# A change to a kernel

A Trainium2 kernel in raw Bass. Each change is traced through the code before it is run; then its result is given, and at the end why.

## The inputs

From the reference program:

~~~python
D_MODEL = 1024
BATCH = 1
SEQ = 1024
DEPTH = 1
DEC_BATCH = 8
DEC_SEQ = 8
PAST_LEN = 4096
PAGE_SIZE = 128
A_HEADS = 6
A_HEAD_DIM = 64
A_WIDTH = A_HEADS * A_HEAD_DIM
DECAY_LORA = 64
ICLR_LORA = 64
GATE_LORA = 128
A_COLS = 3 * A_WIDTH + DECAY_LORA + ICLR_LORA + GATE_LORA
B_HEADS = 6
B_NOPE_DIM = 64
B_ROPE_DIM = 32
B_V_DIM = 64
B_WIDTH = B_HEADS * B_V_DIM
KV_RANK = 256
ROPE_BASE = 10000.0
B_COLS = B_HEADS * (B_NOPE_DIM + B_ROPE_DIM) + KV_RANK + B_ROPE_DIM
Q_BLOCK = 128
C_GROUPS = 4
C_GROUP_DIM = 64
C_WIDTH = C_GROUPS * C_GROUP_DIM
POOL_WINDOWS = (2, 4, 8, 16)
POOL_PREFIX = 15
IN_COLS = A_COLS + B_COLS + C_WIDTH
D_FF = 2816
CONV_WIDTH = 3
NORM_EPS = 1e-6
GN_EPS = A_HEAD_DIM * 1e-5
kernel_name = 'hymba_rwkv7_mla_pool_convglu_step'
~~~

The reference program's inputs, by name, type and shape:

~~~text
x_prompt: float32 [1, 1024, 1024]
x_sample: float32 [8, 8, 1024]
cache_kv_latent: float32 [1, 320, 128, 256]
cache_k_rope: float32 [1, 320, 128, 32]
page_table: int32 [8, 32]
state_wkv: float32 [1, 8, 6, 64, 64]
state_shift: float32 [1, 8, 1408]
state_pool: float32 [1, 8, 15, 256]
state_conv: float32 [1, 8, 2, 2816]
norm_mix_g: float32 [1, 1024]
w_in: float32 [1, 1024, 2528]
mu_shift: float32 [1, 1408]
decay_w0: float32 [1, 384]
decay_w2: float32 [1, 64, 384]
iclr_a0: float32 [1, 384]
iclr_a2: float32 [1, 64, 384]
gate_g2: float32 [1, 128, 384]
k_k: float32 [1, 384]
k_a: float32 [1, 384]
r_k: float32 [1, 6, 64]
lnx_w: float32 [1, 384]
lnx_b: float32 [1, 384]
kv_norm_g: float32 [1, 256]
w_uk: float32 [1, 256, 6, 64]
w_uv: float32 [1, 256, 6, 64]
pool_w: float32 [1, 4, 64, 64]
pool_scale: float32 [1, 256]
w_out: float32 [1, 1024, 1024]
norm_ffn_g: float32 [1, 1024]
w_up: float32 [1, 1024, 5632]
conv_w: float32 [1, 3, 2816]
conv_b: float32 [1, 2816]
w_down: float32 [1, 2816, 1024]
norm_final_g: float32 [1024]
~~~

## The kernel

This version passes the check below. Parts that the changes do not touch are left out, as marked.

~~~python
from contextlib import ExitStack
import numpy as np
import concourse.bass as bass
from concourse import mybir
ALU = mybir.AluOpType
ACT = mybir.ActivationFunctionType
AX_X = mybir.AxisListType.X
AX_XY = mybir.AxisListType.XY
F32 = mybir.dt.float32
F32R = mybir.dt.float32r
I32 = mybir.dt.int32
P = 128
# ... lines 13 to 20 left out
TPAD = TT * P
# ... lines 22 to 51 left out
for _name, _n in (("ident", P), ("ones", P), ("head_ones", P), ("rot", P), ("keep_p", P), ("keep_s", P),
# ... lines 53 to 57 left out
def constants():
# ... lines 59 to 66 left out
    put("head_ones", s // HD == t // HD)
# ... lines 68 to 109 left out
def build(nc, I, outs, upto="all"):
# ... lines 111 to 113 left out
    with ctx:
# ... lines 115 to 132 left out
        PS = [banks8[:, 512 * i:512 * (i + 1)] for i in range(8)]
# ... lines 134 to 154 left out
        mixT = actA[:, :].rearrange("p (k t) -> p k t", k=KD)
# ... lines 156 to 166 left out
        def C(name):
            return con[:, CONST[name][0]:CONST[name][0] + CONST[name][1]]
        ident, ones = C("ident"), C("ones")
# ... lines 170 to 422 left out
        with nc.Block() as block:
# ... lines 424 to 494 left out
            def _(dve):
# ... lines 496 to 530 left out
                def differences(m):
                    u = pl[:, m]
                    for r, src in ((0, sumA), (HD, sumB)):
                        rows = slice(r, r + HD)
                        link(dve.tensor_tensor(src[rows, PRE:PRE + 16], src[rows, PRE:PRE + 16],
                                               C("inv_cnt")[rows, 16 * m:16 * m + 16], ALU.mult))
                        for part in range(2):
# ... lines 538 to 540 left out
                            link(dve.scalar_tensor_tensor(out=x, in0=w, scalar=C("inv_w")[rows, m:m + 1], in1=x,
# ... lines 542 to 581 left out
        with nc.Block() as block:
# ... lines 583 to 610 left out
            def _(act):
# ... lines 612 to 620 left out
                for m in range(2):
                    for c, (t0, n) in enumerate(CH):
                        act.wait_ge(pool_mm, 3 * m + c + 1)
                        nc.scalar.activation(mixT[:, 6 + m, t0:t0 + n], PS[(3, 0)[m] + c][:, 0:n], ACT.Copy,
# ... lines 625 to 668 left out
            def _(pe):
# ... lines 670 to 692 left out
                def turn_halves(jobs):
                    for j in jobs:
# ... lines 695 to 701 left out
                        pe.matmul(PS[3 + j % 3][0:m, 0:n], C("rot")[0:m, 0:m], rp[0:m, a, t0:t0 + n], start=True,
# ... lines 703 to 826 left out
        with nc.Block() as block:
# ... lines 828 to 847 left out
            def _(pool):
# ... lines 849 to 851 left out
                for r in range(4):
                    rows = slice(32 * r, 32 * r + 32)
                    nc.gpsimd.tensor_scalar(row_at[rows], pages[rows].rearrange("p (b g r) -> p b g r", b=NB, r=4)[:, :, :, r],
                                            32.0, C("page_row")[rows], ALU.mult, ALU.add).then_inc(s_ra, 1)
                    old = pages[rows].rearrange("p (f x g r) -> p f x g r", f=2, x=NX, r=4)[:, :, :, :, r]
                    nc.gpsimd.tensor_scalar(rope_part[0][rows], old[:, 0], C("rope_of")[rows, 0:1],
                                            C("rope_row")[rows], ALU.mult, ALU.add).then_inc(s_rb, 1)
                    nc.gpsimd.tensor_scalar(rope_part[1][rows], old[:, 1], C("rope_of")[rows, 1:2], None, ALU.mult
# ... lines 860 to 957 left out
            def _(dve):
                def softmax_max(it):
# ... lines 960 to 964 left out
                    dve.tensor_tensor(own, own, C("causal"), ALU.add).then_inc(sc_masked, 1)
# ... lines 966 to 989 left out
                def write_out(q):
# ... lines 991 to 997 left out
                    dve.tensor_tensor(mixT[:, 3 + m, i * P:(i + 1) * P], out[:, 0:P], spread, ALU.mult
# ... lines 999 to 1181 left out
        with nc.Block() as block:
# ... lines 1183 to 1332 left out
            def _(dve):
# ... lines 1334 to 1406 left out
                    if s >= 1:
                        add_part(s - 1)
                    if s == 1:
                        dve.wait_ge(p_rt, 1)
                        dve.reciprocal(norms[0:96], norms[0:96]).then_inc(p_rr, 1)
                add_part(NSTEP - 1)
                dve.wait_ge(y_mm, 1)
                for h in range(H):
                    r = HD * (h % 2)
                    dve.tensor_copy(mixT[r:r + HD, 3 + h // 2, SEQ:T],
                                    PS[h % 2][r:r + HD, (h // 2) * NS:(h // 2 + 1) * NS])
            @block.scalar
            def _(act):
                def new_token_exps():
                    act.wait_ge(h_run, 1)
                    for x in range(NX):
                        nc.scalar.activation(pr[:, x * NS:(x + 1) * NS].rearrange("p (q c) -> p q c", q=2),
                                             new_scores[:, x], ACT.Exp, bias=run[:, x, 0:1],
                                             accum_out=sums[:, x, 0:1]).then_inc(h_exp, 1)
                    act.wait_ge(h_t, 1)
                    nc.scalar.copy(prT[0:NS, 0:NX * P], PS[6][0:NS]).then_inc(h_cp, 1)
                def exps(s):
                    x, g = steps[s]
                    act.wait_ge(ds_run, s + 1)
                    if s >= 1:
                        act.wait_ge(dp_t, s)
                    dst = pr.rearrange("p (j q c) -> p q j c", q=4, c=32)
                    src = scores_of(s).rearrange("p q (j c) -> p q j c", c=32)
                    nc.scalar.activation(dst, src, ACT.Exp, bias=run[:, x, g + 1:g + 2],
                                         accum_out=sums[:, x, g + 1:g + 2]).then_inc(dp_exp, 1)
                    nc.scalar.activation(fade[:, x, g + 1:g + 2], run[:, x, g:g + 1], ACT.Exp,
                                         bias=run[:, x, g + 1:g + 2], scale=-1.0).then_inc(dp_fade, 1)
                def copy_weights(s):
                    act.wait_ge(dp_t, s + 1)
                    if s == 0:
                        act.wait_ge(h_o, NX)
                    if s >= 1:
                        act.wait_ge(do_mm, parts_done(s - 1))
                    nc.scalar.copy(prT, banks8[:, 4 * 512:6 * 512]).then_inc(dp_cp, 1)
                def copy_joined(x):
                    act.wait_ge(j_t, x + 1)
                    for k in range(2):
                        ins = nc.scalar.copy(o_t[:, k, x * P:(x + 1) * P], PS[5][:, k * P:(k + 1) * P])
                    ins.then_inc(j_cp, 1)
                for m in range(3):
                    nc.scalar.activation(key_sq[m], sT[:, 3 + m], ACT.Square, scale=vec("k_k", m)).then_inc(p_kk, 1)
                act.wait_ge(p_rn0, 1)
                nc.scalar.activation(norms[0:96], norms[0:96], ACT.Sqrt).then_inc(p_rt, 1)
                nc.scalar.activation(sT[0:64, 9], sT[0:64, 9], ACT.Tanh)
                new_token_exps()
                for s in range(NSTEP):
                    x, g = steps[s]
                    if g == 1 and x >= 1:
                        copy_joined(x - 1)
                    exps(s)
                    copy_weights(s)
                copy_joined(NX - 1)
        if upto == "decode":
            return
        new_stage()
        cw = Carve()
        AR = cw.take(3 * TT * 2 * P).rearrange("p (m i w t) -> p m i w t", m=3, i=TT, w=2)
        loop_base = cw.at
        fresh, lg = (cw.take(TPAD) for _ in range(2))
        assert cw.at <= NORMS
        cw = Carve(NORMS + 384)
        cum, dec, icl, kkn = (cw.take(TPAD) for _ in range(4))
        k2 = res[:, 6 * TPAD:7 * TPAD]
        prod, di = wring[:, 1248:1248 + TPAD], wring[:, 1248 + TPAD:1248 + 2 * TPAD]
        nch = SEQ // CHUNK
        dc = piece(3 * (nch + NB)).rearrange("p (m c) -> p m c", m=3)
        tch = [(c * 384, 384) for c in range(3)]
        def tiles3(ap):
            return ap.rearrange("p (i t) -> p i t", t=P)
        (s_fr, n_mm, z_mm, p_tw, p_dve, p_ex, p_go, b_mm, b_cp) = (
            sem("fresh_in"), sem("key_norms_spread"), sem("lora_products"), sem("gates_tanh"), sem("operand_steps"), sem("decays_exp"),
            sem("operands_done"), sem("bonus_summed"), sem("bonus_written"))
        p_prod, p_ch, p_t1, p_k2, p_kk2, p_pool = (
            sem("bonus_product"), sem("operand_chain"), sem("decay_gates"), sem("key_gates"), sem("keys_gated"),
            sem("operands_of_gpsimd"))
# ... lines 1487 to 1492 stand in the diff
            def _(sp):
                sp.dma_start(fresh, I["c_fresh"]).then_inc(s_fr, 16)
            @block.scalar
            def _(act):
                def lora(m, w, dst):
                    for c, (t0, n) in enumerate(tch):
                        act.wait_ge(z_mm, 6 * m + 3 * w + c + 1)
                        nc.scalar.activation(dst[:, t0:t0 + n], PS[3 * w + c][:, 0:n], ACT.Tanh, scale=0.5,
                                             bias=halves[:, 3 * w + m:3 * w + m + 1]).then_inc(p_tw, 1)
                def decay_gates(m):
                    x = lgs[m % 2]
                    if m >= 2:
                        act.wait_ge(p_dve, m - 1)
                    lora(m, 0, x)
                    act.wait_ge(p_tw, 6 * m + 3)
                    nc.scalar.activation(x, x, ACT.Identity, bias=ones[:, 0:1]).then_inc(p_t1, 1)
                def key_gates(m):
                    if m >= 2:
                        act.wait_ge(p_go, m - 1)
                    lora(m, 1, icls[m % 2])
                    act.wait_ge(p_tw, 6 * m + 6)
                    nc.scalar.activation(k2s[m % 2], icls[m % 2], ACT.Identity, scale=halves[:, 6 + m:7 + m],
                                         bias=halves[:, 9 + m:10 + m]).then_inc(p_k2, 1)
                def decays(m):
                    if m >= 2:
                        act.wait_ge(p_go, m - 1)
                        act.wait_ge(p_pool, m - 1)
                    act.wait_ge(p_dve, m + 1)
                    nc.scalar.activation(decs[m % 2], cums[m % 2], ACT.Exp, scale=DECAY / 2).then_inc(p_ex, 1)
                    nc.scalar.activation(dis[m % 2], cums[m % 2], ACT.Exp, scale=-DECAY / 2).then_inc(p_ex, 1)
                decay_gates(0)
                for m in range(3):
                    key_gates(m)
                    decays(m)
                    if m < 2:
                        decay_gates(m + 1)
            @block.gpsimd
            def _(pool):
                for m in range(3):
                    pool.wait_ge(p_ex, 2 * m + 1)
                    nc.gpsimd.tensor_tensor(AR[:, m, :, 1], tiles3(sT[:, m]), tiles3(decs[m % 2]), ALU.mult
                                            ).then_inc(p_pool, 1)
            @block.tensor
            def _(pe):
                def gates(m, w):
                    rows = slice(64 * w, 64 * w + 64)
                    for c, (t0, n) in enumerate(tch):
                        if m >= 1:
                            pe.wait_ge(p_tw, 6 * (m - 1) + 3 * w + c + 1)
                        if (m, w, c) == (0, 1, 2):
# ... lines 1543 to 1548 stand in the diff
                    for c, (t0, n) in enumerate(tch):
                        if m >= 1:
                            pe.wait_ge(p_tw, 6 * m + c + 1)
                        rows = slice(32 * c, 32 * c + 32)
                        pe.matmul(spread_bank(m, c)[:, 0:n], heads_in[rows, m, 32:], norms[rows, 0:n], start=True,
# ... lines 1554 to 1564 stand in the diff
                gates(0, 0)
                norms_spread(0)
                for m, w in ((0, 1), (1, 0), (1, 1)):
                    gates(m, w)
                for m in range(3):
                    pe.wait_ge(p_prod, m + 1)
                    bonus_sums(m, 0)
                    bonus_sums(m, 1)
                    if m < 2:
                        norms_spread(m + 1)
                    bonus_sums(m, 2)
                    if m == 0:
                        gates(2, 0)
                        gates(2, 1)
            @block.vector
            def _(dve):
                link = chain(dve, p_ch)
                def of_chunks(ap, w):
                    return ap.rearrange("p (c t) -> p c t", t=w)
                def scan(m):
                    dve.wait_ge(p_t1, m + 1)
                    if m >= 2:
                        dve.wait_ge(p_ex, 2 * (m - 1))
                    dve.tensor_tensor_scan(cums[m % 2], fresh, lgs[m % 2], 0.0, ALU.mult, ALU.add).then_inc(p_dve, 1)
# ... lines 1589 to 1594 stand in the diff
                    dve.wait_ge(b_cp, 6 * m + 3)
                def bonus_product(m):
                    k2 = k2s[m % 2]
                    dve.wait_ge(p_k2, m + 1)
                    dve.tensor_tensor(k2, k2, sT[:, 3 + m], ALU.mult).then_inc(p_kk2, 1)
                    dve.wait_ge(p_kk2, m + 1)
                    if m >= 1:
                        dve.wait_ge(b_mm, 3 * m)
                    dve.scalar_tensor_tensor(out=prod, in0=sT[:, m], scalar=vec("r_k", m), in1=k2, op0=ALU.mult,
                                             op1=ALU.mult).then_inc(p_prod, 1)
                def erase_keys(m):
                    dec = decs[m % 2]
                    dve.wait_ge(p_ex, 2 * m + 1)
                    dve.tensor_copy(dc[:, m, 0:nch], dec[:, CHUNK - 1:SEQ:CHUNK])
                    dve.tensor_copy(dc[:, m, nch:], dec[:, SEQ + TS - 1:T:TS])
                    x = AR[:, m, 0:TT - 1, 0].rearrange("p i (c t) -> p i c t", t=CHUNK)
                    y, d = (z[:, 0:SEQ].rearrange("p (i c t) -> p i c t", i=TT - 1, t=CHUNK) for z in (kkn, dec))
                    for c in range(2):
                        dve.scalar_tensor_tensor(out=x[:, :, c, 1:], in0=y[:, :, c, 1:], scalar=-1.0,
                                                 in1=d[:, :, c, :CHUNK - 1], op0=ALU.mult, op1=ALU.mult)
                    dve.tensor_scalar(x[:, :, :, 0], y[:, :, :, 0], -1.0, None, ALU.mult)
                    x = of_chunks(AR[:, m, TT - 1, 0], TS)
                    y, d = (of_chunks(z[:, SEQ:TPAD], TS) for z in (kkn, dec))
                    dve.scalar_tensor_tensor(out=x[:, :, 1:], in0=y[:, :, 1:], scalar=-1.0, in1=d[:, :, :TS - 1],
                                             op0=ALU.mult, op1=ALU.mult)
                    dve.tensor_scalar(x[:, :, 0], y[:, :, 0], -1.0, None, ALU.mult)
                def write_keys(m):
                    dve.wait_ge(p_ex, 2 * m + 2)
                    dve.tensor_tensor(sT[:, 3 + m], k2s[m % 2], dis[m % 2], ALU.mult)
                    dve.wait_ge(p_pool, m + 1)
                    dve.scalar_tensor_tensor(out=sT[:, m], in0=icls[m % 2], scalar=0.5, in1=dis[m % 2], op0=ALU.mult,
                                             op1=ALU.mult).then_inc(p_go, 1)
# ... lines 1627 to 1633 stand in the diff
                    keys_normed(m)
                    if m == 0:
                        scan(0)
                    bonus_product(m)
                    link(dve.scalar_tensor_tensor(out=icls[m % 2], in0=icls[m % 2], scalar=1.0, in1=kkn, op0=ALU.add,
                                                  op1=ALU.mult))
                    erase_keys(m)
                    if m < 2:
                        scan(m + 1)
                    write_keys(m)
                    bonus(m)
                dve.wait_ge(p_go, 3)
        if upto == "operands":
            return
        new_stage()
        at3 = [0]
        def rr(n):
            at3[0] += n
            assert at3[0] <= KD * T
            return res[:, at3[0] - n:at3[0]]
        class Strand:
            def __init__(self, take):
                def heads(w):
                    return take(H * w).rearrange("p (h w) -> p h w", h=H)
                self.nat_b, self.nat_k, self.nat_v = (take(AW) for _ in range(3))
                self.am, self.oq, self.mp, self.wu = (heads(P) for _ in range(4))
                self.nd, self.ndt, self.n2, self.n2t = (heads(HD) for _ in range(4))
                self.t, self.off, self.tt, self.u = (heads(HD) for _ in range(4))
                self.n4, self.n4t, self.n8t = self.nd, self.ndt, self.n2
                self.rt, self.gts = (take(2 * 3 * HD).rearrange("p (c m t) -> p c m t", c=2, m=3) for _ in range(2))
        cw = Carve(loop_base)
        strands = [Strand(rr), Strand(cw.take)]
        states = sT[:, 9, 0:768].rearrange("p (s m v) -> p s m v", s=4, m=3)
        NPT_ = TT - 1
        def opening(i):
            return [(i, "nat", 3), (i, "NQ", 0)]
        def levels(i):
            if i == NPT_:
                return [[(i, "MP", 0), (i, "P2", 0)], [(i, "T2", 0), (i, "P4", 0), (i, "MV", 0)],
                        [(i, "nat", 0), (i, "T4", 0)], [(i, "nat", 1)], [(i, "nat", 2)],
                        [(i, "AP", 0), (i, "AP", 1)], [(i, "RT", 0)]]
            return [[(i, "MP", 0), (i, "P2", 0)],
                    [(i, "T2", 0), (i, "P4", 0), (i, "MV", 0)],
                    [(i, "T4", 0), (i, "P8", 0)], [(i, "T8", 0), (i, "nat", 0)], [(i, "YT", 0)],
                    [(i, "H1", 0), (i, "nat", 1)], [(i, "H2", 0), (i, "nat", 2)], [(i, "H3", 0)],
                    [(i, "AP", 0), (i, "AP", 1)], [(i, "RT", 0), (i, "G", 0)]]
        def joins(i):
            return [(i, "YV", 0), (i, "HS", 0)]
        prompt_ops = opening(0) + opening(1)
        for a in range(0, NPT_, 2):
            b = a + 1
            for of_a, of_b in zip(levels(a), levels(b)):
                both = of_a + of_b
                prompt_ops += [o for o in both if o[1] != "nat"] + [o for o in both if o[1] == "nat"]
            following = opening(a + 2)
            prompt_ops += joins(a) + [(a, "CH", 0)] + joins(b) + [(a, "S", 0), (a, "S", 1), (a, "CH", 1)]
            prompt_ops += following[:2] + [(b, "CH", 0)] + following[2:] + [(b, "S", 0), (b, "S", 1), (b, "CH", 1)]
            if b + 2 < NPT_:
                prompt_ops += opening(b + 2)
        sample_ops = [o for level in levels(NPT_) for o in level]
        all_ops = prompt_ops + sample_ops
        number = {o: n for n, o in enumerate(all_ops)}
        def op(i, what, k=0):
            return number[i, what, k]
        ON_DVE = {"NQ", "MP", "T2", "T4", "T8", "H1", "H2", "H3", "RT", "G", "CH"}
        IN_PLACE = {"CH": "HS", "S": "YV"}
        TWO_BANKS = {"NQ", "MP", "RT", "G", "HS", "YV"}
        def by_dve(n):
            _, what, k = all_ops[n]
            return what in ON_DVE or (what, k) == ("AP", 0)
        def turned_after(i):
            return ("NQ", "P2", "P4", "T8") if i < NPT_ else ("NQ", "P2", "T4")
        turn_number = {}
        for i, what, _ in all_ops:
            if what in turned_after(i):
                turn_number[i, what] = len(turn_number)
        def by_act(n):
            return not by_dve(n) and all_ops[n][1] not in IN_PLACE.values()
        dve_before, act_before = [0], [0]
        for n in range(len(all_ops)):
# ... lines 1714 to 1744 left out
        eye2 = C("eye2")
# ... lines 1746 to 1875 left out
        def take_dve(dve, ops):
            def of_parity(ap, f):
                return ap.rearrange("p (m f) w -> p m f w", f=2)[:, :, f, :]
            def mask(name, w):
                return C(name).unsqueeze(1).broadcast_to([P, 3, w])
# ... lines 1881 to 1987 left out
        of_sequence = C("seq_of")[0:NS, :].unsqueeze(1).unsqueeze(3).broadcast_to([NS, 2, NB, HD])
# ... lines 1989 to 2153 left out
        with nc.Block() as block:
# ... lines 2155 to 2238 left out
            def _(dve):
# ... lines 2240 to 2248 left out
                def gate(j):
# ... lines 2250 to 2253 left out
                    dve.tensor_tensor(mixT[:, m, t0:t0 + n], PS[5 + j % 3][:, 0:n], yout[j % 6][:, 0:n], ALU.mult
# ... lines 2255 to 2266 left out
            def _(pool):
                for j, (m, c) in enumerate(jobs):
# ... lines 2269 to 2271 left out
                    nc.gpsimd.tensor_tensor(o[:, 0:n], o[:, 0:n], mixT[:, m, t0:t0 + n], ALU.add
# ... lines 2273 to 2356 left out
        with nc.Block() as block:
# ... lines 2358 to 2547 left out
            def _(act):
# ... lines 2549 to 2553 left out
                for c, k in parts:
                    t0, n = CH[c]
                    nc.scalar.copy(mx2[0][:, k, t0:t0 + n], mixT[:, k, t0:t0 + n]).then_inc(x_hi, 1)
# ... lines 2557 to 2607 left out
            def _(dve):
# ... lines 2609 to 2664 left out
                for j, (c, k) in enumerate(parts):
                    t0, n = CH[c]
                    dve.wait_ge(x_hi, j + 1)
                    dve.tensor_tensor(mx2[1][:, k, t0:t0 + n], mixT[:, k, t0:t0 + n],
# ... lines 2669 to 2762 left out
~~~

## The check

Each version is built for the chip and then run in the instruction-level simulator with its race detector on. The run must end, and the outputs must be finite and agree with the reference within bounds. A version can fail by a data race, a semaphore race, a deadlock, NaN or inf, wrong values, a read of memory that it has not written, or a refusal by the build. The simulator fills memory that was never written with NaN and refuses most reads of bytes that still belong to an earlier tile.

## Change 1, to the kernel above

~~~diff
--- before.py
+++ after.py
@@ -1487,6 +1487,8 @@
         lgs, cums, decs, icls, k2s, dis = ([x, res[:, n * TPAD:(n + 1) * TPAD]]
                                            for n, x in enumerate((lg, cum, dec, icl, k2, di)))
         with nc.Block() as block:
+            def bonus_bank(c):
+                return PS[(6, 7, 3)[c]]
             def spread_bank(m, c):
                 return PS[(6, 7, 5)[c] if m == 0 else c]
             @block.sync
@@ -1543,6 +1545,8 @@
                             pe.wait_ge(b_cp, 3)
                         if (m, w) == (2, 0):
                             pe.wait_ge(b_cp, 6 + c + 1)
+                        if (m, w, c) == (2, 1, 0):
+                            pe.wait_ge(b_cp, 6)
                         pe.matmul(PS[3 * w + c][:, 0:n], w2[rows, m * P:(m + 1) * P], sT[rows, 9, t0:t0 + n],
                                   start=True, stop=True).then_inc(z_mm, 1)
                 def norms_spread(m):
@@ -1554,11 +1558,13 @@
                                   stop=True).then_inc(n_mm, 1)
                 def bonus_sums(m, c):
                     t0, n = CH[c]
-                    if m == 0 or c == 2:
-                        pe.wait_ge(b_cp, 6 * m + 4 if c == 2 else c + 1)
+                    if c == 2:
+                        pe.wait_ge(p_tw, 6 * min(m + 1, 2) + 4)
+                        if m >= 1:
+                            pe.wait_ge(b_cp, 6 * m)
                     else:
-                        pe.wait_ge(b_cp, 6 * m)
-                    pe.matmul(PS[6 + c % 2][:, 0:n], C("head_ones"), prod[:, t0:t0 + n], start=True,
+                        pe.wait_ge(b_cp, 6 * m if m else c + 1)
+                    pe.matmul(bonus_bank(c)[:, 0:n], C("head_ones"), prod[:, t0:t0 + n], start=True,
                               stop=True).then_inc(b_mm, 1)
                 pe.wait_ge(s_w2, 48)
                 pe.wait_ge(s_hd, 16)
@@ -1589,6 +1595,8 @@
                 def keys_normed(m):
                     for c, (t0, n) in enumerate(tch):
                         dve.wait_ge(n_mm, 3 * m + c + 1)
+                        if m >= 1 and c == 0:
+                            dve.wait_ge(b_cp, 6 * m - 2)
                         dve.scalar_tensor_tensor(out=kkn[:, t0:t0 + n], in0=sT[:, 3 + m, t0:t0 + n],
                                                  scalar=vec("k_k", m), in1=spread_bank(m, c)[:, 0:n],
                                                  op0=ALU.mult, op1=ALU.mult).then_inc(b_cp, 1)
@@ -1627,7 +1635,7 @@
                 def bonus(m):
                     for c, (t0, n) in enumerate(CH):
                         dve.wait_ge(b_mm, 3 * m + c + 1)
-                        dve.tensor_tensor(mixT[:, m, t0:t0 + n], PS[6 + c % 2][:, 0:n],
+                        dve.tensor_tensor(mixT[:, m, t0:t0 + n], bonus_bank(c)[:, 0:n],
                                           sT[:, 6 + m, t0:t0 + n], ALU.mult).then_inc(b_cp, 1)
                 dve.wait_ge(s_fr, 16)
                 for m in range(3):
~~~

### Trace

1. The hunks in order.
 - Hunk 1 adds `bonus_bank(c)`, giving PSUM banks 6, 7, 3 for c = 0, 1, 2. The old code used 6, 7, 6.
 - Hunk 2 adds `pe.wait_ge(b_cp, 6)` before the bank-3 matmul of `gates(2, 1)`.
 - Hunk 3 rewrites the waits of `bonus_sums`. For c = 2 it takes `p_tw` at 6·min(m+1, 2)+4, plus `b_cp` 6m when m ≥ 1. Its destination moves to `bonus_bank(c)`.
 - Hunk 4 adds a DVE wait `b_cp >= 6m-2` at c = 0 of `keys_normed`, for m ≥ 1.
 - Hunk 5 makes `bonus(m)` read `bonus_bank(c)`.

2. Counter tables.
 - ACT alone increments `p_tw` in these lines. Its order is `decay_gates(0)`, `key_gates(0)`, `decays(0)`, `decay_gates(1)`, and so on, so `lora(m, w)` chunk c is count 6m+3w+c+1. `key_gates(1)` gives 10, 11, 12. `decay_gates(2)` gives 13 to 15. `key_gates(2)` gives 16 to 18.
 - DVE alone increments `b_cp`. `keys_normed(0)` gives 1–3, `bonus(0)` 4–6, `keys_normed(1)` 7–9, `bonus(1)` 10–12, `keys_normed(2)` 13–15, `bonus(2)` 16–18.
 - PE increments `b_mm` three times per m. No count has a second engine behind it, and each rises in that engine's program order.

3. PE order and banks: `gates(0,0)` on 0, 1, 2; `norms_spread(0)` on 6, 7, 5; `gates(0,1)` on 3, 4, 5; `gates(1,0)` on 0, 1, 2; `gates(1,1)` on 3, 4, 5. Then for m = 0: bonus on 6 and 7, `norms_spread(1)` on 0, 1, 2, bonus on 3, `gates(2,0)` on 0, 1, 2, `gates(2,1)` on 3, 4, 5. For m = 1: bonus on 6 and 7, `norms_spread(2)` on 0, 1, 2, bonus on 3. For m = 2: bonus on 6, 7, 3.

4. Does `bonus_sums(0, 2)` overwrite bank 3 while ACT still reads it? The last contents are `gates(1, 1)` chunk 0. ACT reads them in `lora(1, 1)`, whose activation carries count 6+3+0+1 = 10. The new wait is 6·min(1, 2)+4 = 10. The increment sits on the reading activation, and the Trainium skill's PSUM page says an engine-attached update fires on completion. The ACT read is therefore over, and later ACT chunks read banks 4 and 5.

5. Does `gates(2, 1)` chunk 0 overwrite the bonus sum before DVE takes it? `bonus(0)` at c = 2 reads bank 3 and raises `b_cp` to 6. The added wait asks for exactly 6. The condition `(m, w, c) == (2, 1, 0)` selects `PS[3 * 1 + 0]`, which is bank 3. `gates(2, 0)` already waited for 7, 8 and 9, so the order was present twice.

6. Middle trip, `bonus_sums(1, 2)`: it waits for `p_tw` 16 and `b_cp` 6. Bank 3 holds `gates(2, 1)` chunk 0, read by ACT at count 12+3+0+1 = 16. The earlier DVE reader ended at `b_cp` 6. Last trip, `bonus_sums(2, 2)`: min(3, 2) = 2 gives 16 again, already met, since no `gates(3, …)` exists. The previous reader of bank 3 is `bonus(1)` c = 2 at `b_cp` 12, and 6·2 = 12 is awaited. Both trips are closed.

7. Banks 6 and 7. At m = 0, `6 * m if m else c + 1` gives 1 and 2, the `keys_normed(0)` reads of banks 6 and 7. At m = 1 it gives 6, at m = 2 it gives 12: all of the previous `bonus`. The values are the old ones. Bank 6 no longer has a second sum inside a trip, so dropping `6m+4` removes no needed PSUM order. `bonus(m)` waits for `b_mm` 3m+c+1 and reads through the same bank function that PE wrote.

8. Can the new `p_tw` waits close a cycle?
 - m = 0, count 10: ACT must pass `decays(0)`, needing `p_dve` 1 from `scan(0)`. DVE issues this before `bonus_product(0)`, and its own wait is only for `p_t1` 1. `key_gates(1)` has no `p_go` wait and needs `z_mm` 10, already issued by PE in `gates(1, 1)`. It arrives.
 - m = 1, count 16: `decays(1)` needs `p_dve` 2, which is `scan(1)` in DVE trip 0. `decay_gates(2)` needs `z_mm` 13–15, from `gates(2, 0)`. `key_gates(2)` needs `p_go` 1, from `write_keys(0)`, and `z_mm` 16 from `gates(2, 1)`. PE issues both gates before the m = 1 bonus.
 - The gates themselves need `b_cp` 7–9, from `keys_normed(1)`. That needs `n_mm` 4–6 from `norms_spread(1)`, which stands ahead of them on PE. `bonus(0)` needs `b_mm` 3, also ahead. No loop back to PE remains.

9. DVE trip 1 up to `bonus(1)`: `bonus_product(1)` waits for `p_k2` 2 and `b_mm` 3. `scan(2)` needs `p_t1` 3 and `p_ex` 2. `write_keys(1)` needs `p_ex` 4 and `p_pool` 2. ACT's matching steps come before or beside count 16 and do not wait for `bonus(1)`. DVE trip 2 needs `b_mm` 6, whose last part needs count 16, traced above.

10. What did the removed `b_cp >= 6m+4` on PE also order? Formerly DVE's wait for `b_mm` 3m+3 implied that `bonus(m)` c = 0, and the DVE work before it, had completed. The Trainium skill's VectorE page warns that DRAIN does not make a same-engine read-after-write safe, so lost indirect orders matter. The next DVE work is `keys_normed(m+1)`, which rewrites `kkn`, read by `erase_keys(m)`. The added wait at trip m+1 is 6(m+1)-2 = 6m+4: 4 for trip 1 and 10 for trip 2, the same count. It stands before the first write of `kkn`. DVE raises that count itself earlier, so it cannot block.

11. Does anything between `bonus` c = 0 and that wait depend on the lost order? Chunks 1 and 2 write disjoint `mixT` columns, reading `sT[:, 6 + m]` and their own banks. After them come only the `n_mm` and new waits. Later operations, such as `bonus_product(m+1)`, stand behind `b_cp` 6(m+1)+3, which covers all earlier DVE work in queue order.

12. `prod` reuse: `bonus_product(m)` still waits for `b_mm` 3m, which counts the c = 2 matmul as well, so moving that matmul's bank leaves this guard intact. The matmul reads `prod` after `p_prod` m+1. Each destination stays within one bank, and PE writes and DVE reads of PSUM are legal. After the last trip DVE still waits for `p_go` 3. The following stage's bank uses are partly left out, but each `bonus` chunk still counts on `b_mm`.

13. Weighing: no fault is found. The riskiest new access is PE's write of bank 3 in `bonus_sums(m, 2)`, between ACT's gate reads and the next gate matmul. It is closed by `pe.wait_ge(p_tw, 6 * min(m + 1, 2) + 4)` and, on the far side, `pe.wait_ge(b_cp, 6)`. The indirect order lost on DVE is restored by the `6 * m - 2` wait. The forecast is that the version passes.

Verdict before the run: it passes the check (chance of passing: 93 in 100).

### Result

The version passed the check.

## Why change 1 passed

A near version failed with a data race:

~~~text
RaceCondition: Single-core race (core 0)
WRITE(work_55) without proper synchronization with prior op READ(work_55) which is DVE instruction #693, but this WRITE is only synchronized with DVE instructions through #690.
Prior Instruction I-8120 : DVE TensorScalarPtr out=[dt.float32@work_55_set+1:[[15296, 128], [256, 8], [1, 63]]] in=[dt.float32@work_55_set+14081:[[15296, 128], [128, 8], [1, 63]], -1, dt.float32@work_55_set+11776:[[15296, 128], [128, 8], [1, 63]]] op0=AluOpType.mult reverse0=False op1=AluOpType.mult reverse1=False apply_transpose=False is_tensor_scalar_addr=False is_scalar_tensor_tensor=True is_tensor_tensor_scan=False negate_second_output=False 
[cut]
~~~

From that version to this one:

~~~diff
--- before.py
+++ after.py
@@ -1596,4 +1596,6 @@
                     for c, (t0, n) in enumerate(tch):
                         dve.wait_ge(n_mm, 3 * m + c + 1)
+                        if m >= 1 and c == 0:
+                            dve.wait_ge(b_cp, 6 * m - 2)
                         dve.scalar_tensor_tensor(out=kkn[:, t0:t0 + n], in0=sT[:, 3 + m, t0:t0 + n],
                                                  scalar=vec("k_k", m), in1=spread_bank(m, c)[:, 0:n],
~~~

The most fragile place is `kkn`, one buffer shared by all three trips. In trip m, `erase_keys(m)` reads it; then `keys_normed(m+1)` overwrites it on the same engine.

Before change 1, PE waited for `b_cp` 6m+4 ahead of the c = 2 bonus sum. DVE's wait for `b_mm` 3m+3 in `bonus(m)` therefore also showed that the c = 0 bonus step, and the DVE work ahead of it, was complete. Change 1 has PE wait on `p_tw` and, for m ≥ 1, `b_cp` 6m. That loses this indirect order. `dve.wait_ge(b_cp, 6 * m - 2)` restores it with counts 4 and 10, placed before chunk 0 is written.

The near version lacks only that wait. Its message names the prior read as DVE #693: a multiply by -1 over 8 runs of 63, with output offset 1 and inputs at 14081 and 11776. This is the first `scalar_tensor_tensor` of `erase_keys(0)`, reading `kkn` and `dec`. The text of the writing instruction is cut; it is likely chunk 0 of `keys_normed(1)`. The write was ordered only through #690.

The deciding rule, that queue order on DVE does not order a write after an earlier read, comes from the message. The VectorE page measures only the read-after-write case. A chip run is not run.

The trace in hindsight. The forecast was right. Step 10 decided it: it found the order lost with the removed `b_cp` 6m+4 wait, named `kkn` as the buffer at stake, and recounted the added wait as 4 and 10. Step 13 ranked PE's bank 3 write as the riskiest access, while the near version's run shows that the `kkn` overwrite fails once its wait is missing. Step 10's support from the VectorE page concerns a read-after-write; the case here is a write after a read, which the message settles for the checker. Step 12 left the following stage's banks open, as those lines are left out; the pass settles that for the simulator.

To carry over. When a cross-engine wait is removed or replaced, follow what its round trip also proved about the signalling engine's own earlier work, and check that every buffer this engine later overwrites still has a wait or an explicit drain covering its last read.
